# A change to a kernel

A Trainium2 kernel in raw Bass. Each change is traced through the code before it is run; then its result is given, and at the end why.

## The inputs

From the reference program:

~~~python
D_MODEL = 1024
BATCH = 1
SEQ = 256
DEPTH = 2
LRU_WIDTH = 512
LRU_BLOCKS = 8
LRU_BLOCK = LRU_WIDTH // LRU_BLOCKS
LRU_C = 8.0
CONV_WIDTH = 4
RWKV_HEADS = 8
RWKV_HEAD = 64
RWKV_WIDTH = RWKV_HEADS * RWKV_HEAD
W_LORA = 64
A_LORA = 64
G_LORA = 128
LN_X_EPS = 1e-5 * RWKV_HEAD
MLSTM_HEADS = 8
MLSTM_HEAD = 128
MLSTM_WIDTH = MLSTM_HEADS * MLSTM_HEAD
MLSTM_CHUNK = 128
D_FF = 2816
N_EXPERTS = 8
TOP_K = 2
EXPERT_BLOCK = 256
RMS_EPS = 1e-6
EVEN_IN = 2 * LRU_WIDTH + 3 * RWKV_WIDTH + W_LORA + A_LORA + G_LORA
ODD_IN = 2 * MLSTM_WIDTH + 2 * MLSTM_HEADS
kernel_name = 'hybrid_rglru_rwkv7_mlstm_moe'
~~~

The reference program's inputs, by name, type and shape:

~~~text
x: float32 [1, 256, 1024]
l0_norm_mix: float32 [1024]
l0_w_in: float32 [1024, 2816]
l0_conv_w: float32 [4, 512]
l0_conv_b: float32 [512]
l0_gate_a_w: float32 [8, 64, 64]
l0_gate_a_b: float32 [512]
l0_gate_x_w: float32 [8, 64, 64]
l0_gate_x_b: float32 [512]
l0_lru_lambda: float32 [512]
l0_shift_mu: float32 [1792]
l0_w0: float32 [512]
l0_w_up: float32 [64, 512]
l0_a0: float32 [512]
l0_a_up: float32 [64, 512]
l0_g_up: float32 [128, 512]
l0_k_k: float32 [512]
l0_k_a: float32 [512]
l0_r_k: float32 [8, 64]
l0_ln_x_w: float32 [512]
l0_ln_x_b: float32 [512]
l0_w_out: float32 [1024, 1024]
l0_norm_ffn: float32 [1024]
l0_ffn_w1: float32 [1024, 2816]
l0_ffn_w3: float32 [1024, 2816]
l0_ffn_w2: float32 [2816, 1024]
l1_norm_mix: float32 [1024]
l1_w_in: float32 [1024, 2064]
l1_conv_w: float32 [4, 1024]
l1_conv_b: float32 [1024]
l1_wq: float32 [8, 128, 128]
l1_wk: float32 [8, 128, 128]
l1_wv: float32 [8, 128, 128]
l1_ig_b: float32 [8]
l1_fg_b: float32 [8]
l1_mh_norm_w: float32 [1024]
l1_w_out: float32 [1024, 1024]
l1_norm_ffn: float32 [1024]
l1_router: float32 [1024, 8]
l1_moe_w1: float32 [8, 1024, 2816]
l1_moe_w3: float32 [8, 1024, 2816]
l1_moe_w2: float32 [8, 2816, 1024]
final_norm: float32 [1024]
~~~

## The kernel

This version passes the check below. Parts that the changes do not touch are left out, as marked.

~~~python
from contextlib import ExitStack
import numpy as np
import concourse.bass as bass
from concourse import mybir
ALU = mybir.AluOpType
ACT = mybir.ActivationFunctionType
AX = mybir.AxisListType
F32 = mybir.dt.float32
I32 = mybir.dt.int32
U32 = mybir.dt.uint32
U8 = mybir.dt.uint8
P = 128
T = 256
D = 1024
KD = D // P
CH = T // P
# ... lines 17 to 23 left out
E = 8
# ... lines 25 to 29 left out
SLOTS = 96
PASSES = -(-T // SLOTS)
HALF = F // 2
QN = HALF // 4
NB = QN // 32
STAGES = 2 * E
UNITS = STAGES * KD
PAIRED = E * NB
USLOTS = 10
# ... lines 39 to 54 left out
EPS, MEAN_D, ONES, BLK, IDENT, BLKM, SU, FLOOR, IOTA, ROWS = [2 * (i > 0) + P * (i - (i > 0)) for i in range(10)]
# ... lines 56 to 62 left out
def constants():
    s, t = np.arange(P)[:, None], np.arange(P)[None, :]
    c = np.zeros((P, NCONST), np.float32)
    c[:, IDENT:IDENT + P] = s == t
# ... lines 67 to 98 left out
    first = np.concatenate([(s // 2 == t // 2) & (s % 2 == 0) & (t % 2 == 1), low[:, 0] > 0], 1).astype(np.uint8)
    return c, first
def hybrid_rglru_rwkv7_mlstm_moe(nc, A, out):
    ctx = ExitStack()
    with ctx:
# ... lines 104 to 108 left out
        W = sb("W", [P, 3 * REG + D])
# ... lines 110 to 114 left out
        S = sb("S", [P, SLOT9 + 8 * QN])
# ... lines 116 to 120 left out
        ps = ctx.enter_context(nc.psum_tensor("ps", [P, 8, 512], F32))
# ... lines 122 to 128 left out
        def con(at, rows=slice(0, P), n=P):
            return cf[rows, at:at + n]
# ... lines 131 to 243 left out
        SG = view(S, take(E * T), "p (e t) -> p e t", e=E, t=T)
        OH = view(S, take(CH * E * SLOTS), "p (c e s) -> p c e s", c=CH, e=E, s=SLOTS)
        xtok = xn[:, :, :].rearrange("p (c k) t -> p c (k t)", c=CH)
# ... lines 247 to 249 left out
        xmv = SG[:, :, :].rearrange("p (c e) t -> p c (e t)", c=CH)
        landed, turned = SG[:, 0:3, :].rearrange("p e t -> p (e t)"), SG[:, 3:6, :].rearrange("p e t -> p (e t)")
# ... lines 252 to 257 left out
        w2t = [W[:, at1 + 2 * D * i:at1 + 2 * D * (i + 1)] for i in range(4)] + [S[:, at:at + 2 * D] for at in (PAIR4, PAIR5, PAIR6)]
        w2t += [x[:, :, :].rearrange("p k t -> p (k t)")]
        at1 += 2 * D * 4
        ye = W[:, at1:at1 + D]
# ... lines 262 to 265 left out
        LAST = UNITS - KD
        wrow = slots[LAST % USLOTS][:, 0:D]
        yback = [slots[(LAST - 2 + a) % USLOTS][:, D * c:D * (c + 1)] for a in range(2) for c in range(CH)]
        fsum, ftot, frec = misc[:, 88:92], misc[:, 92:94], misc[:, 94:96]
        junk = hidT[:, :, :, :].rearrange("p b t n -> p (b t n)")[:, 0:2048].rearrange("p (c n) -> p c n", c=4)
# ... lines 271 to 288 left out
        in_x, in_con, in_late = sem("in_x"), sem("in_con"), sem("in_late")
        in_d = [sem(f"in_d{i}") for i in range(7)] + [in_x]
        in_win = in_d[0:7]
# ... lines 292 to 294 left out
        U_BASE, D_BASE = [4, 4, 3, 1, 1, 1, 1, 0, 0, 3], 1
        in_xm, in_z, in_qkv, in_wo1, in_rt, in_wrt = sem("in_xm"), sem("in_z"), sem("in_qkv"), sem("in_wo1"), sem("in_rt"), sem("in_wrt")
# ... lines 297 to 301 left out
        sq_done, mean_done, root_done, xn_done = sem("sq_done"), sem("mean_done"), sem("root_done"), sem("xn_done")
# ... lines 303 to 306 left out
        z_done, sg_done, am_done, a_done, g_done, g_out, cum_done, e_done = [sem(n) for n in
            ("z_done", "sg_done", "am_done", "a_done", "g_done", "g_out", "cum_done", "e_done")]
# ... lines 309 to 335 left out
            ("xm_out", "z_out", "conv1", "xc_done", "qkv_done", "qk_out", "kv_out")]
        kq_done, dlog_done, exp_done, sT_done, nd_done, nd_out = [sem(n) for n in
            ("kq_done", "dlog_done", "exp_done", "sT_done", "nd_done", "nd_out")]
        rden_done, rms_done, yt_done, ytr_done, y1_done = [sem(n) for n in
            ("rden_done", "rms_done", "yt_done", "ytr_done", "y1_done")]
        wrt_done, parts_out, ms_out = sem("wrt_done"), sem("parts_out"), sem("ms_out")
        lg_done, tk_done, tk_out, rt_exp_in, rt_exp, sel_done, pos_done, count_out, slots_done, flag_done = [sem(n) for n in
            ("lg_done", "tk_done", "tk_out", "rt_exp_in", "rt_exp", "sel_done", "pos_done", "count_out", "slots_done", "flag_done")]
        count_done = sem("count_done")
        oh_done, ohg_done, sgt_done, sg_out = [sem(n) for n in ("oh_done", "ohg_done", "sgt_done", "sg_out")]
        m_u, m_silu, m_hid, m_ht, m_d, m_yout, m_sc, m_add, m_gather, m_xg = [sem(n) for n in
            ("m_u", "m_silu", "m_hid", "m_ht", "m_d", "m_yout", "m_sc", "m_add", "m_gather", "m_xg")]
        pool_io, g_in, y_sent = sem("pool_io"), sem("g_in"), sem("y_sent")
        pos_shifted, PS0 = flag_done, 1
        xs_done, XS0 = lam_exp, 1
        y_half, YH0 = xt_init, 1
        in_wf, WF0 = in_wo0, 16
# ... lines 353 to 358 stand in the diff
        def unit_in(n, u):
            s = unit_slot(n, u)
            before = U_BASE[s]
            for m in range(n):
                before += len([v for v in range(UNITS) if unit_slot(m, v) == s])
            return 16 * (before + u // (OVER_SLOTS if n else USLOTS) + 1)
        def pair_slot(n, v):
            return v % (OVER_PAIRS if n else DSLOTS)
        def pair_in(n, v):
            s = pair_slot(n, v)
# ... lines 369 to 374 stand in the diff
        def xgs(n):
            return 0 if n == 0 else 20 * n - 16
        def sgs(n):
            return 0 if n == 0 else 4 * n - 3
        def tiles(n, g):
            return (0, 2) if n == 0 and g // 2 in SMALL else (0, 1, 2)
        def hids(n, g):
            return sum(len(tiles(m, i)) for m in range(n) for i in range(STAGES)) + sum(len(tiles(n, i)) for i in range(g))
        def yts(n):
            return 0 if n == 0 else (E + 1) * n - 1
        def gins(e):
            return sum(16 * len(tiles(0, 2 * i)) for i in range(1, e + 1))
        def sents(e):
            return sum(16 if i in SMALL else 32 for i in range(e))
        SQ = {"mix0": 0, "ffn0": 1, "mix1": 2, "ffn1": 3, "final": 4}
        def pairs_behind(g, k):
            e, turns = (g - 1) // 2, {}
            if g in (0, STAGES - 1):
# ... lines 393 to 408 left out
        def half(i):
            return slice(HD * i, HD * i + HD)
# ... lines 411 to 414 left out
        TA, TB = slice(0, P), slice(P, 2 * P)
        @block.sync
        def _(sp):
# ... lines 418 to 453 left out
            sp.dma_start(wgt, A["wgt"].rearrange("p (k n) -> p k n", k=KD)).then_inc(in_rt, 16)
# ... lines 455 to 463 left out
            sp.wait_ge(in_m, IM0 + 16)
            for h in range(8):
                sp.dma_start(m_all[:, h, :], m_rows[h:h + 1, :].broadcast_to([P, T])).then_inc(in_m, 16)
            u13 = A["moe13"].rearrange("(u p) n -> u p n", p=P)
            u2 = A["moe2"].rearrange("(u p) n -> u p n", p=P)
            expert = {}
            def read_experts():
                for p in range(1, E):
                    expert[p] = sp.value_load(chosen_expert[0:1, p:p + 1], min_val=1, max_val=E - 1)
            def chosen_rows(src, p, i, n):
                at = sp.snap(expert[p] * n + i, min_val=n, max_val=E * n - 1)
                return src[bass.ds(at, 1)].rearrange("u p n -> (u p) n")
            def load_u(n, u):
                p, i = divmod(u, 2 * KD)
                src = chosen_rows(u13, p, i, 2 * KD) if p else u13[u]
                sp.dma_start(w13[unit_slot(n, u)], src.rearrange("p (w q n) -> p w q n", w=2, q=4)).then_inc(in_u[unit_slot(n, u)], 16)
# ... lines 480 to 485 stand in the diff
                if u + ahead < UNITS:
                    sp.wait_ge(m_u, UNITS * n + u + 1)
                    load_u(n, u + ahead)
            def refill_up(n, g):
                for k in range(KD):
                    refill_unit(n, g * KD + k)
            def refill_down(n, pair):
                ahead = OVER_PAIRS if n else DSLOTS
                if pair + ahead < PAIRED:
                    sp.wait_ge(m_d, PAIRED * n + pair + 1)
                    load_d(n, pair + ahead)
            def first_refills():
                for g in range(STAGES):
                    for k in range(KD):
                        refill_unit(0, g * KD + k)
                        if g * KD + k == KD + 2:
                            sp.wait_ge(ix_done, IX0 + 1)
                            load_d(0, 6)
                        for e, p in pairs_behind(g, k):
                            if NB * e + p + DSLOTS < NB * (E - 1):
                                refill_down(0, NB * e + p)
                for pair in range(NB * (E - 1) - DSLOTS, PAIRED - DSLOTS):
                    refill_down(0, pair)
                sp.wait_ge(m_u, LAST + 1)
                sp.dma_start(wrow, A["wf"].broadcast_to([P, D])).then_inc(in_wf, 16)
            def refills(n):
                refill_up(n, 0)
                for e in range(E):
                    refill_up(n, 2 * e + 1)
                    for p in range(5):
                        refill_down(n, NB * e + p)
                    if e < E - 1:
                        refill_up(n, 2 * e + 2)
                    for p in range(5, NB):
                        refill_down(n, NB * e + p)
# ... lines 521 to 546 left out
            first_refills()
            with sp.If(over != 0):
                sp.wait_ge(in_wf, WF0 + 16)
                for n in range(1, PASSES):
                    read_experts()
                    sp.wait_ge(m_u, UNITS * n)
                    for i in range(OVER_SLOTS):
                        load_u(n, i)
                    sp.wait_ge(m_d, NB * E * n)
                    for v in range(OVER_PAIRS):
                        load_d(n, v)
                    if n == 1:
                        sp.wait_ge(m_add, adds(1, 0))
                        sp.wait_ge(pool_io, 16 * 11)
                        for c in range(CH):
                            sp.dma_start(xback[:, c, :], x_rows[1 + P * c:1 + P * (c + 1), :]).then_inc(in_xr, 16)
                    refills(n)
# ... lines 564 to 570 stand in the diff
        def _(pool):
            n = [0]
            def step(ins):
                n[0] += 1
                ins.then_inc(pool_seq, 1)
                pool.wait_ge(pool_seq, n[0])
            nc.gpsimd.memset(lxp[:, :, 0:3], 0.0).then_inc(zeroed, 1)
            pool.wait_ge(in_late, 48)
            pool.wait_ge(proj, 1)
            nc.gpsimd.tensor_copy(XX[:, :, :, :, :].rearrange("p q x j t -> p (q x j) t"),
                                  con(EYE, n=L).unsqueeze(1).broadcast_to([P, 32, L])).then_inc(xt_init, 1)
            pool.wait_ge(e_done, 2)
            pool.wait_ge(ops_done, 1)
            for src, dst in ((Bm, Bs), (Kt, Ks)):
                nc.gpsimd.tensor_tensor(dst.rearrange("p j (c t) -> p (j c) t", c=NC), src[:, :, :].rearrange("p j (c t) -> p (j c) t", c=NC),
                                        DSC.rearrange("p j c -> p (j c)").unsqueeze(2).broadcast_to([P, 4 * NC, L]), ALU.mult).then_inc(scaled, 1)
            pool.wait_ge(m_raw, 2)
# ... lines 588 to 614 left out
            for e in range(E - 1):
                pool.wait_ge(m_yout, e + 1)
                nc.gpsimd.indirect_dma_start(y_rows.rearrange("r (h n) -> (r h) n", h=2), bass.IndirectOffsetOnAxis(ap=sidx[:, 0, e:e + 1], axis=0),
                                             ye[:, 0:512], None, bounds_check=2 * YROWS - 1, oob_is_err=False).then_inc(y_sent, 16)
                if e not in SMALL:
                    nc.gpsimd.indirect_dma_start(y_rows.rearrange("r (h n) -> (r h) n", h=4), bass.IndirectOffsetOnAxis(ap=sidx[:, 1, e:e + 1], axis=0),
                                                 ye[:, 512:768], None, bounds_check=4 * YROWS - 1, oob_is_err=False).then_inc(y_sent, 16)
# ... lines 622 to 629 left out
        def _(pe):
            def mm(o, l, r, start, stop, **kw):
                return nc.tensor.matmul(o, l, r, start=start, stop=stop, **kw)
# ... lines 633 to 636 left out
            def drained(turn):
                kind, i = TURNS[turn]
# ... lines 639 to 644 left out
            def project(turn):
                i = TURNS[turn][1]
# ... lines 647 to 649 left out
                if turn >= 4:
                    drained(turn - 4)
                for u in range(2):
                    for k in range(KD):
                        if i == 2 and u == 0:
                            pe.wait_ge(xn_done, k + 1)
                        ins = mm(ps[:, turn % 4, u * T:(u + 1) * T], win[b][:, k, c0 + u * P:c0 + (u + 1) * P],
                                 xn[:, k, :], k == 0, k == KD - 1)
                ins.then_inc(proj, 1)
            def lru_gate(turn):
                i = TURNS[turn][1]
                drained(turn - 4)
                for u in range(2):
                    j = 2 * (i % 2) + u
                    ins = mm(ps[:, turn % 4, u * T:(u + 1) * T], (gate_a, gate_x)[i // 2][:, j, :], xc0[:, j, :], True, True)
                ins.then_inc(lgate, 1)
            def pair(i):
# ... lines 667 to 672 left out
                for j in range(4):
                    for u in range(2):
                        for par in range(2):
                            h, c = half(par), 2 * c2 + u
                            t = slice(c * L, (c + 1) * L)
# ... lines 678 to 683 left out
            def transposed(i, src):
                for c in range(CH):
                    for j in range(4):
                        ins = nc.tensor.transpose(ps[:, 4 + (2 * i + c) % 4, j * P:(j + 1) * P], src[:, j, c * P:(c + 1) * P], con(IDENT))
                    ins.then_inc(tr_done, 1)
            for half_k in range(2):
                pe.wait_ge((in_win[0], in_win2)[half_k], 16)
                for u in range(2):
                    for k in range(4 * half_k, 4 * half_k + 4):
                        pe.wait_ge(xw_done, k + 1)
                        ins = mm(ps[:, 0, u * T:(u + 1) * T], win[0][:, k, u * P:(u + 1) * P], xwa[:, k, :],
                                 k == 0 and u == 0, k == KD - 1, skip_group_check=True)
# ... lines 696 to 744 left out
            for turn in range(10, 14):
                lru_gate(turn)
# ... lines 747 to 778 left out
            def cols(c2, j):
                return slice(c2 * T + j * L, c2 * T + (j + 1) * L)
            def values_in(c2):
                for j in range(4):
                    for u in range(2):
                        for par in range(2):
                            ins = mm(ps[half(u), par, cols(c2, j)], NR[half(u), 2 * c2 + par, j, 0, :], Vt[half(u), c2, j, half(par)],
                                     c2 == 0 and j == 0, c2 == 0 and u == 0, skip_group_check=True)
                return ins
            def values_state(c):
                c2, u = divmod(c, 2)
                for j in range(4):
                    for par in range(2):
                        mm(ps[half(par), 4 + u, cols(c2, j)], Ktk[half(u), c2, j, half(par)], Vt[half(u), c2, j, half(par)],
                           c2 == 0 and j == 0, False, skip_group_check=True)
            def values_out(u):
                for c2 in range(CH):
                    for j in range(4):
                        for par in range(2):
                            mm(ps[half(par), 6 + u, cols(c2, j)], Vt[half(u), c2, j, half(par)], NR[half(u), 2 * c2 + par, j, 1, :],
                               c2 == 0 and j == 0, False, skip_group_check=True)
# ... lines 800 to 804 left out
            for c in range(NC):
                c2, u = divmod(c, 2)
                hu = half(u)
                if c:
                    pe.wait_ge(st_out, c)
                    for j in range(4):
                        for par in range(2):
                            h = half(par)
                            ins = mm(ps[hu, par, cols(c2, j)], AR[h, j, c, 0, :], ST[h, c - 1, j, :], False, True, skip_group_check=True)
                    ins.then_inc(nv_done, 1)
                    for j in range(4):
                        for par in range(2):
                            h = half(par)
                            mm(ps[h, 6 + u, cols(c2, j)], ST[h, c - 1, j, :], AR[h, j, c, 1, :], False, False, skip_group_check=True)
# ... lines 819 to 826 left out
                if c < NC - 1:
                    for j in range(4):
                        for par in range(2):
                            ins = mm(ps[half(par), 4 + u, cols(c2, j)], Bt[hu, c2, j, half(par)], U[hu, c2, par, j, :], False, True, skip_group_check=True)
# ... lines 831 to 833 left out
                for j in range(4):
                    for par in range(2):
                        ins = mm(ps[half(par), 6 + u, cols(c2, j)], U[hu, c2, par, j, :], RBt[hu, 2 * c2 + par, j, :], False, True, skip_group_check=True)
                ins.then_inc(y_done, 1)
            def project_out(w, ds, ks):
                for d in ds:
                    for k in ks:
                        ins = mm(ps[:, d // 2, (d % 2) * T:(d % 2 + 1) * T], w[:, k, d * P:(d + 1) * P],
                                 xn[:, k, :], k == 0 and d % 2 == 0, k == KD - 1, skip_group_check=True)
# ... lines 843 to 860 left out
            def up_unscaled(f):
                pe.wait_ge(in_f13[0], 16)
                for k in range(KD):
                    pe.wait_ge(xw_done, KD + k + 1)
                    for a in range(2):
                        ins = mm(ps[:, 4 + f, a * T:(a + 1) * T], f13[0][:, a, k, f * P:(f + 1) * P], xw0[:, k, :],
                                 k == 0 and a == 0, k == KD - 1, skip_group_check=True)
                ins.then_inc(up_done, 1)
            def product(q, r, first, weights, moving):
                sides, kn = weights.shape[1], weights.shape[2]
                for a in range(sides):
                    for k in range(kn):
                        ins = mm(ps[:, region(q, r), a * P:(a + 1) * P], weights[:, a, k, :], moving[:, k, :],
                                 first and a == 0 and k == 0, k == kn - 1, skip_group_check=True)
                ins.then_inc(prod, 1)
            def up_pair(p):
# ... lines 877 to 879 left out
                if p == 1:
                    pe.wait_ge(root_done, 2)
                    pe.wait_ge(xn_done, KD + 4)
# ... lines 883 to 905 left out
            def down_pair(d):
# ... lines 907 to 912 left out
                for i in range(NPAIR):
                    if i == NPAIR - 1:
                        pe.wait_ge(hid_done, NPAIR)
                    ins = mm(ps[:, region(q, 0), TA], raw[:, 0, i, TA], hs[:, i, 0, :], i == 0, i == NPAIR - 1, skip_group_check=True)
# ... lines 917 to 936 left out
            def project_unscaled(i):
                for k in range(KD):
                    pe.wait_ge(xw_done, 2 * KD + k + 1)
                    for u in range(2):
                        ins = mm(ps[:, 6 + i, u * T:(u + 1) * T], wxm[:, k, (2 * i + u) * P:(2 * i + u + 1) * P], xw1[:, k, :],
                                 k == 0 and u == 0, k == KD - 1, skip_group_check=True)
# ... lines 943 to 947 left out
            pe.wait_ge(in_rt, 16)
            for k in range(KD):
                pe.wait_ge(xn_done, 2 * KD + k + 1)
# ... lines 951 to 953 left out
            for i in range(2, 8):
# ... lines 955 to 957 left out
                if i == 5:
                    pe.wait_ge(rows_done, 1)
                    for n, (r, c) in enumerate(((8, 0), (8, 1), (4, 0), (3, 0), (3, 1))):
                        ins = nc.tensor.transpose(ps[:, 5, 8 * n:8 * n + 8], row[:, r, c * P:(c + 1) * P], cf[0:8, IDENT:IDENT + 8])
# ... lines 962 to 1008 left out
            def channels(h):
# ... lines 1010 to 1014 left out
                for c in range(CH):
                    ins = nc.tensor.transpose(ps[:, 4 + (h + 2) % 4, c * P:(c + 1) * P], yt[:, h, c, :], con(IDENT))
# ... lines 1017 to 1037 left out
            for turn, (square, k) in enumerate([(0, k) for k in range(6)] + [(1, k) for k in range(6)] + [(0, 6), (0, 7), (1, 6), (1, 7)]):
                g = slice(32 * (turn % 4), 32 * (turn % 4) + 32)
                if square:
                    pe.wait_ge(sq_done, 3 * KD + k + 1)
                    ins = mm(ps[g, 0, 0:T], con(MEANS, n=32), sq2[:, k, :], turn < 4, turn >= 12)
                else:
                    pe.wait_ge(res_done, 16 + max(k + 1, 2))
                    ins = mm(ps[g, 0, 0:T], wrt[:, k, :], x[:, k, :], turn < 4, turn >= 12)
            ins.then_inc(mean_done, 1)
            def tokens(i):
                for c in range(CH):
                    for k in range(4):
                        ins = nc.tensor.transpose(ps[:, 4 + 2 * i + c, k * P:(k + 1) * P], x[:, 4 * i + k, c * P:(c + 1) * P], con(IDENT))
# ... lines 1051 to 1064 left out
            def gather_first(j):
# ... lines 1066 to 1070 left out
                for k in (2 * j, 2 * j + 1):
                    for c in range(CH):
                        ins = mm(ps[:, 6 + j % 2, (k % 2) * SLOTS:(k % 2 + 1) * SLOTS],
                                 xtok[:, c, k * P:(k + 1) * P], OH[:, c, 0, :], c == 0, c == 1)
# ... lines 1075 to 1098 left out
            def slot_rows():
                pe.wait_ge(oh_done, 2)
                for bank, b0, b1 in ((6, 0, 512), (7, 512, E * SLOTS)):
                    for c in range(CH):
                        ins = mm(ps[:, bank, 0:b1 - b0], con(ONES), OH[:, c, :, :].rearrange("p e s -> p (e s)")[:, b0:b1], c == 0, c == 1)
                ins.then_inc(rr_done, 1)
            def scatter_matrices(n):
                pe.wait_ge(ohg_done, n + 1)
                if n == 0:
                    for c in range(CH):
                        ins = nc.tensor.transpose(ps[:, 7, T + c * P:T + (c + 1) * P], OHg[:, E - 1, c, :], con(IDENT))
                    ins.then_inc(sgt_done, 1)
                    return
                for i in range(4):
                    if i >= 2:
                        pe.wait_ge(sg_out, sgs(n) + i - 1)
                    for u in range(2):
# ... lines 1116 to 1140 stand in the diff
                e = g // 2
                if g >= 4 and g % 2 == 0 and n:
                    pe.wait_ge(m_add, adds(n, e - 1))
                if n == 0 and g == 0:
                    pe.wait_ge(count_out, 1)
                if n == 0 and g >= 2 and g % 2 == 0:
                    pe.wait_ge(xg_done, XG0 + e)
                if n and g in (0, 2, 8):
                    pe.wait_ge(m_xg, xgs(n) + {0: 4, 2: 12, 8: 20}[g])
                before = (n, g - 1) if g else (n - 1, STAGES - 1)
                for k in range(KD):
                    u = g * KD + k
                    pe.wait_ge(in_u[unit_slot(n, u)], unit_in(n, u))
                    rows = xg_over[:, e] if n else xg[:, (e + 1) % 2]
                    if n == 0 and g == 0:
                        pe.wait_ge(m_xg, k // 2 + 1)
                    for t in tiles(n, g):
                        if k == 0 and (n or g):
                            pe.wait_ge(m_hid, hids(*before) + (tiles(*before).index(t) + 1 if t in tiles(*before) else 0))
# ... lines 1160 to 1162 left out
                                         w13[unit_slot(n, u)][:, w, q, :], k == 0, k == KD - 1)
                    ins.then_inc(m_u, 1)
                    if n == 0 and g == 0 and k < 2:
                        gather_first(k + 2)
                    for e2, p in pairs_behind(g, k) if n == 0 else ():
                        down(0, e2, p)
            def down(n, e, p):
                if p == 0:
                    pe.wait_ge(m_ht, hids(n, 2 * e + 1))
                    if n or e:
                        pe.wait_ge(m_yout, yts(n) + e)
                    if n == 0 and e == 0:
                        pe.wait_ge(ix_done, IX0 + 1)
                        pe.wait_ge(sg_out, 1)
                if p == 5:
                    pe.wait_ge(m_ht, hids(n, 2 * e + 2))
                v = NB * e + p
# ... lines 1180 to 1185 stand in the diff
                            for g in range(4):
                                ins = mm(ps[32 * g:32 * g + 32, 7, 0:T], hidT[:, h, 1, 32 * b:32 * b + 32], w2p[:, u, T * g:T * (g + 1)],
                                         p == 0 and u == 0, p == NB - 1 and u == 1, skip_group_check=True)
                        continue
                    for g in range(4):
                        i, odd = divmod(g, 2)
                        u, t = (odd, 1) if turn == 2 else (turn, 2 * odd)
                        h, b = divmod(2 * p + u, NB)
                        ins = mm(ps[32 * g:32 * g + 32, 6 + turn // 2, :], hidT[:, h, t, 32 * b:32 * b + 32],
                                 w2p[:, u, 512 * i:512 * (i + 1)], p == 0 and turn != 1, p == NB - 1 and turn != 0,
                                 skip_group_check=True)
                ins.then_inc(m_d, 1)
            def first_experts():
                slot_rows()
                scatter_matrices(0)
# ... lines 1201 to 1206 stand in the diff
            def experts(n):
                gather(n, 0)
                up(n, 0)
                scatter_matrices(n)
                gather(n, 1)
                up(n, 1)
                gather(n, 2)
                pe.wait_ge(m_xg, xgs(n) + 20)
                for p in range(5):
                    down(n, 0, p)
                for e in range(E):
                    if e < E - 1:
                        up(n, 2 * e + 2)
                    for p in range(5, NB):
                        down(n, e, p)
                    if e < E - 1:
# ... lines 1223 to 1235 left out
            with pe.If(over != 0):
                for n in range(1, PASSES):
                    pe.wait_ge(m_add, adds(n, 0))
                    experts(n)
        @block.scalar
        def _(act):
            n = [0]
            def step(ins):
                n[0] += 1
                ins.then_inc(act_seq, 1)
                act.wait_ge(act_seq, n[0])
# ... lines 1247 to 1251 left out
            def norm_squares(ready, squares=xn):
                for k in range(KD):
                    ready(k)
                    A_(squares[:, k, :], x[:, k, :], ACT.Square).then_inc(sq_done, 1)
            def norm_root(i, bank):
                A_(misc[:, 86:87], con(EPS, n=1), ACT.Sqrt)
                act.wait_ge(mean_done, i + 1)
                if i:
                    act.wait_ge(xn_done, KD * min(i, 3))
# ... lines 1261 to 1283 left out
            A_(tmp[:, :, :], kk[:, :, :], ACT.Square).then_inc(kk_sq, 1)
# ... lines 1285 to 1294 left out
            A_(Ep[:, :, :, :], Ep[:, :, :, :], ACT.Exp, scale=-DECAY).then_inc(e_done, 1)
            A_(DSC, DSC, ACT.Exp, scale=-DECAY).then_inc(e_done, 1)
# ... lines 1297 to 1358 left out
            A_(y0f[:, :, :], y1f[:, :, :], ACT.Square).then_inc(ln_sq, 1)
# ... lines 1360 to 1375 left out
            for d in range(ND):
                act.wait_ge(prod, prods(NPAIR + d, P1))
                A_(u1[:, TA], ps[:, region(NPAIR + d, 0), TA], ACT.Copy).then_inc(u1_out, 1)
                for k in (2 * d, 2 * d + 1):
                    act.wait_ge(res_done, 8 + k + 1)
                    A_(sq1[:, k, :], x[:, k, :], ACT.Square).then_inc(sq_done, 1)
# ... lines 1382 to 1415 left out
            def head_root(i):
                act.wait_ge(rden_done, i + 1)
                for h in (2 * i, 2 * i + 1):
                    for c in range(CH):
                        ins = A_(yt[:, h, c, :], hr[:, h, c, 0:P], ACT.Square, scale=rden[:, h, c:c + 1], accum_out=ssq[:, h, c:c + 1])
# ... lines 1421 to 1428 left out
            def tokens_out(i):
                for c in range(CH):
                    act.wait_ge(tk_done, 2 * i + c + 1)
                    A_(xtok[:, c, 512 * i:512 * (i + 1)], ps[:, 4 + 2 * i + c, :], ACT.Copy).then_inc(tk_out, 1)
# ... lines 1433 to 1436 left out
            def gathered(n, i):
                e0, e1 = GATHERS[i]
                for k in range(KD):
                    if i == 0:
                        act.wait_ge(m_gather, xgs(n) + k // 2 + 1)
                        src = ps[:, k // 2 if n else 6 + k // 2 % 2, (k % 2) * (e1 - e0) * SLOTS:(k % 2 + 1) * (e1 - e0) * SLOTS]
                    else:
                        act.wait_ge(m_gather, xgs(n) + 4 + 8 * (i - 1) + k + 1)
                        src = ps[:, 6 + k % 2, 0:(e1 - e0) * SLOTS]
                    ins = A_(xg_over[:, e0:e1, k, :] if n else xg[:, 1:2, k, :], src.rearrange("p (e s) -> p e s", e=e1 - e0), ACT.Copy, scale=col("moe_norm" if i else "l1_norm_ffn", k))
                    if i or k % 2:
                        ins.then_inc(m_xg, 1)
            def scatter_matrices(n):
                for i in range(4):
                    act.wait_ge(sgt_done, sgs(n) + i + 1)
                    A_(SG[:, 2 * i:2 * i + 2, :].rearrange("p e t -> p (e t)"), ps[:, 6 + i % 2, :], ACT.Copy).then_inc(sg_out, 1)
            def gate(n, g):
                act.wait_ge(m_u, KD * (STAGES * n + g + 1))
                for j, t in enumerate(tiles(n, g)):
                    i = hids(n, g) + j
                    if i >= 2:
                        act.wait_ge(m_hid, i - 1)
                    A_(sil[:, i % 2, :], ps[:, 2 * t, 0:QN], ACT.Silu).then_inc(m_silu, 1)
            def expert_out(n, e):
                act.wait_ge(m_d, NB * (E * n + e + 1))
                if n == 0:
                    if e:
                        act.wait_ge(y_sent, sents(e))
                    if e in SMALL:
                        A_(ye[:, 0:512], ps[:, 6, :], ACT.Copy).then_inc(m_yout, 1)
                    else:
                        A_(ye[:, 0:512], ps[:, 6, :], ACT.Copy)
                        A_(ye[:, 512:768], ps[:, 7, 0:T], ACT.Copy).then_inc(m_yout, 1)
                    return
                act.wait_ge(m_sc, adds(n, e))
                for i in range(2):
                    for b2 in range(1 if e == E - 1 else 2):
                        ins = A_(ye[64 * b2:64 * b2 + 64, 512 * i:512 * (i + 1)], ps[64 * i:64 * i + 64, 6 + b2, :], ACT.Copy)
# ... lines 1475 to 1495 left out
            for c in range(CH):
                ins = A_(xmv[:, c, :].rearrange("p (i k d) -> p i k d", i=4, k=KD), xtok[:, c, :].rearrange("p (i d k) -> p i k d", i=4, k=KD),
                   ACT.Copy, scale=rt[:, 6, 4 + c:5 + c])
                ins.then_inc(xs_done, 1)
            act.wait_ge(flag_done, 1)
            over = act.value_load(flag[0:1, 0:1], min_val=0, max_val=1)
            experts(0)
            with act.If(over != 0):
                for turn in range(1, PASSES):
                    expert_out(turn - 1, E - 1)
                    if turn == 1:
                        act.wait_ge(in_xr, XR0 + 32)
                        for c in range(CH):
                            A_(xsc[:, c, :].rearrange("p (i d k) -> p i k d", i=4, k=KD), xback[:, c, :].rearrange("p (i k d) -> p i k d", i=4, k=KD),
                               ACT.Copy).then_inc(xs_done, 1)
                    experts(turn)
                expert_out(PASSES - 1, E - 1)
                act.wait_ge(m_sc, adds(PASSES, 0))
# ... lines 1514 to 1521 stand in the diff
        @block.vector
        def _(dve):
            V = nc.vector
            n = {}
            def step(ins, s=dve_seq):
                n[s.name] = n.get(s.name, 0) + 1
                ins.then_inc(s, 1)
                dve.wait_ge(s, n[s.name])
            def log1p_exp(y, s, s2, acc, top, out_scale, out):
                step(V.tensor_scalar(s, y, 2.0, None, ALU.add))
                step(V.reciprocal(s, s))
                step(V.tensor_tensor(s, y, s, ALU.mult))
                step(V.tensor_tensor(s2, s, s, ALU.mult))
                step(V.tensor_scalar(acc, s2, 1.0 / 17, None, ALU.mult))
                for d in (15, 13, 11, 9, 7, 5, 3):
                    step(V.scalar_tensor_tensor(acc, acc, 1.0 / d, s2, ALU.add, ALU.mult))
# ... lines 1538 to 1543 left out
            def normed(i, name, dst):
                if i > 2:
                    inverse_root(i)
                for k in range(KD):
                    V.scalar_tensor_tensor(dst[:, k, :], x[:, k, :], col(name, k), rs[:, :], ALU.mult, ALU.mult).then_inc(xn_done, 1)
# ... lines 1549 to 1556 left out
            for k0, got_x in ((0, in_x), (4, in_x2)):
# ... lines 1558 to 1560 left out
                for k in ((2,), (4, 6))[k0 // 4]:
                    dve.wait_ge(sq_done, k + 2)
# ... lines 1563 to 1613 left out
            dve.wait_ge(e_done, 1)
# ... lines 1615 to 1625 left out
            def pair(i):
                c2, kind = divmod(i, 3)
                dve.wait_ge(pair_done, i + 1)
                for par in range(2):
                    q, src = 2 * c2 + par, ps[:, 4 + 2 * (i % 2) + par, :]
                    wide = src.rearrange("p (j a t) -> p j a t", j=4, a=2)
                    narrow = src[:, 0:T].rearrange("p (j t) -> p j t", j=4)
                    if kind == 0:
                        ins = V.tensor_tensor(NR[:, q].rearrange("p j a t -> p j (a t)"), src.rearrange("p (j n) -> p j n", j=4),
# ... lines 1635 to 1712 left out
            for i in range(2):
                j0 = slice(2 * i, 2 * i + 2)
# ... lines 1715 to 1721 left out
            def residual(k0, done, count, weight=None, dst=None, squares=None):
                def squares_added(k):
                    dve.wait_ge(sq_done, KD + k0 + k + 2)
                    step(V.tensor_tensor(squares[:, 0:2, :], squares[:, 0:2, :], squares[:, k:k + 2, :], ALU.add))
                for d in range(4):
                    dve.wait_ge(done, count(d))
# ... lines 1728 to 1770 left out
            for f in range(2):
# ... lines 1772 to 1774 left out
                if f == 0:
                    normed(1, "l0_norm_ffn", xn)
                    dve.wait_ge(xn_done, 2 * KD)
# ... lines 1778 to 1815 left out
            def squares_added(k):
                dve.wait_ge(sq_done, 2 * KD + k + 2)
# ... lines 1818 to 1863 left out
            for c in range(CH):
                o = slice(c * P, (c + 1) * P)
# ... lines 1866 to 1906 left out
            def denominators(i):
                hs = slice(2 * i, 2 * i + 2)
# ... lines 1909 to 1912 left out
            def normalised(i):
                hs = slice(2 * i, 2 * i + 2)
# ... lines 1915 to 2038 left out
            def slots():
# ... lines 2040 to 2056 left out
                dve.wait_ge(sgt_done, 1)
                dve.wait_ge(pool_io, 16 * 7)
                V.tensor_copy(SG[:, E - 2, :], ps[:, 7, T:2 * T]).then_inc(sg_out, 1)
                step(V.tensor_scalar(vrow[:, 0:21], tok4[:, 0:21], 0.0, 8.0 * T, ALU.is_equal, ALU.mult))
                step(V.tensor_scalar(tok4, tok4, 4.0, con(QUARTER, n=1), ALU.mult, ALU.add))
                V.tensor_copy(gidx[:, 21:24], tok4[:, 21:24])
                V.tensor_tensor(gidx[:, 0:21], tok4[:, 0:21], vrow[:, 0:21], ALU.add).then_inc(ix_done, 1)
            def gathered(e):
                dve.wait_ge(g_in, gins(e))
                for b in tiles(0, 2 * e):
                    ins = V.transpose(turned[:, T * b:T * (b + 1)], landed[:, T * b:T * (b + 1)])
                step(ins)
                w0 = VECS["moe_norm"]
                for b in tiles(0, 2 * e):
                    ins = V.tensor_tensor(xg[:, (e + 1) % 2, :, 32 * b:32 * b + 32], turned[:, T * b:T * (b + 1)].rearrange("p (k s) -> p k s", k=KD),
                                          vec[:, w0:w0 + KD].unsqueeze(2).broadcast_to([P, KD, 32]), ALU.mult)
                ins.then_inc(xg_done, 1)
# ... lines 2074 to 2082 stand in the diff
                    V.tensor_copy(ye[64:128, 512 * i:512 * (i + 1)], ps[64 * i:64 * i + 64, 7, :]).then_inc(y_half, 1)
            def hidden(n, g):
                e, h = divmod(g, 2)
                for j, t in enumerate(tiles(n, g)):
                    i = hids(n, g) + j
                    dve.wait_ge(m_silu, i + 1)
                    if i:
                        dve.wait_ge(m_ht, i)
                    V.tensor_tensor(hid, sil[:, i % 2, :], ps[:, 2 * t + 1, 0:QN], ALU.mult).then_inc(m_hid, 1)
                    dve.wait_ge(m_hid, i + 1)
                    if t == 0:
                        if g == 0:
                            dve.wait_ge(sgt_done, sgs(n + 1))
                        if g >= 2:
                            dve.wait_ge(m_d, NB * (E * n + e - 1) + (NB if h else 6))
                    V.transpose(hidT[:, h, t, :], hid).then_inc(m_ht, 1)
            def experts(n):
                hidden(n, 0)
                if n == 0:
                    slots()
                if n == 0:
                    gathered(1)
                hidden(n, 1)
                if n == 0:
                    gathered(2)
                for e in range(E):
                    if e < E - 1:
                        hidden(n, 2 * e + 2)
                        hidden(n, 2 * e + 3)
                        if n == 0 and e + 3 < E:
                            gathered(e + 3)
                        if n:
                            for c in range(CH):
                                add(n, e, c)
                    elif n == 0:
                        dve.wait_ge(pool_io, 16 * 11)
# ... lines 2119 to 2130 stand in the diff
            experts(0)
            with dve.If(over != 0):
                dve.wait_ge(xs_done, XS0 + CH)
                for turn in range(1, PASSES):
                    added(turn - 1)
                    V.tensor_scalar(rt[:, 14:16, :], rt[:, 14:16, :], -float(SLOTS), None, ALU.add).then_inc(pos_shifted, 1)
                    dve.wait_ge(pos_shifted, PS0 + turn)
                    gather_matrices(range(0, 1), False)
                    gather_matrices(range(1, E), False)
                    scatter_rows(range(E), ROWS)
                    experts(turn)
                dve.wait_ge(m_sc, adds(PASSES, 0))
# ... lines 2143 to 2159 stand in the diff
            total(1)
            scaled(0, 1)
            inverse(1)
            scaled(1, 0)
            scaled(1, 1)
def inputs_of(i):
    def a(name):
        return np.asarray(i[name])
    o = {}
    o["xT"] = np.ascontiguousarray(a("x")[0].T)
    vecs = np.zeros((P, NV), np.float32)
    for name, at in VECS.items():
        if name == "moe_norm":
            v = a("l1_norm_ffn").reshape(P, KD)
        else:
            v = a(name).reshape(-1, P).T
        vecs[:, at:at + v.shape[1]] = v
# ... lines 2177 to 2206 left out
    w2 = a("l1_moe_w2").reshape(E, 4, 2, NB, 32, D).transpose(0, 2, 3, 1, 4, 5)
    o["moe2"] = np.ascontiguousarray(w2.reshape(PAIRED, 2, P, D).transpose(0, 2, 1, 3)).reshape(PAIRED * P, 2 * D)
# ... lines 2209 to 2220 left out
~~~

## The check

Each version is built for the chip and then run in the instruction-level simulator with its race detector on. The run must end, and the outputs must be finite and agree with the reference within bounds. A version can fail by a data race, a semaphore race, a deadlock, NaN or inf, wrong values, a read of memory that it has not written, or a refusal by the build. The simulator fills memory that was never written with NaN and refuses most reads of bytes that still belong to an earlier tile. The race detector takes semaphore waits and drains, with what follows from them, as order. Queue order serves between TensorE's matmuls and transposes, except in the row-tile case below; on another engine it does not order a compute instruction's write after an earlier compute instruction's read, whatever the distance. It also counts as data races, when nothing orders them, two engines on one PSUM bank and 32-partition quadrant, reads included; two matmuls from different row tiles of one tiling mode into one bank and quadrant; and two Pool instructions in which different Q7 cores both read or both write the same 16 partitions, the cores being counted from each operand's start partition. A wait on an engine's compute instruction covers its earlier compute instructions. Most reads of SBUF or PSUM bytes last written under another tensor's name are refused, padding included.

## Change 1, to the kernel above

~~~diff
--- before.py
+++ after.py
@@ -353,6 +353,7 @@
         rr_done, RR0 = z_done, 1
         ix_done, IX0 = sp4_done, 1
         xg_done, XG0 = omm_done, 3
+        y_sum, YS0 = e_done, 2
         ADDS = 4
         def unit_slot(n, u):
             return u % (OVER_SLOTS if n else USLOTS)
@@ -369,6 +370,8 @@
             before = D_BASE
             for m in range(n):
                 before += len([i for i in range(PAIRED) if pair_slot(m, i) == s])
+            if n and s == pair_slot(0, PAIRED - 1):
+                before += 1
             return 16 * (before + v // (OVER_PAIRS if n else DSLOTS) + 1)
         def adds(n, e):
             return 0 if n == 0 else ADDS + (2 * E + 2) * (n - 1) + 2 * e
@@ -480,6 +483,11 @@
             def load_d(n, v):
                 p, i = divmod(v, NB)
                 src = chosen_rows(u2, p, i, NB) if p else u2[v]
+                if n == 0 and v == PAIRED - 1:
+                    for u in range(2):
+                        o = slice(D * u, D * (u + 1))
+                        sp.dma_start(w2t[pair_slot(n, v)][:, o], src[:, o]).then_inc(in_d[pair_slot(n, v)], 16)
+                    return
                 sp.dma_start(w2t[pair_slot(n, v)], src).then_inc(in_d[pair_slot(n, v)], 16)
             def refill_unit(n, u):
                 ahead = OVER_SLOTS if n else USLOTS
@@ -564,7 +572,7 @@
                 sp.wait_ge(m_u, UNITS * PASSES)
                 sp.dma_start(wrow, A["wf"].broadcast_to([P, D])).then_inc(in_wf, 16)
             for c, i in ((0, 0), (0, 1), (1, 0), (1, 1)):
-                sp.wait_ge(xn_done, 3 * KD + 4 + 2 * c + i + 1)
+                sp.wait_ge(xn_done, 3 * KD + 2 * c + i + 1)
                 sp.dma_start(out[c * P:(c + 1) * P, 512 * i:512 * (i + 1)], xtok[:, c, 512 * i:512 * (i + 1)]).then_inc(stored, 16)
             sp.wait_ge(stored, 16 * 4)
         @block.gpsimd
@@ -1116,25 +1124,29 @@
                         for c in range(CH):
                             ins = nc.tensor.transpose(ps[:, 6 + i % 2, u * T + c * P:u * T + (c + 1) * P], OHg[:, 2 * i + u, c, :], con(IDENT))
                     ins.then_inc(sgt_done, 1)
+            def residual_in(c):
+                for i in range(2):
+                    mm(ps[:, 2 * c + i, :], con(IDENT), xtok[:, c, 512 * i:512 * (i + 1)], True, False, skip_group_check=True)
             def scatter(n, e, c):
                 if n == 0:
                     if c == 0:
-                        pe.wait_ge(m_hid, hids(0, STAGES))
                         pe.wait_ge(m_yout, E)
                     for i in range(2):
                         h = half(i)
-                        mm(ps[:, 2 * c + i, :], SG[h, E - 2, c * P:(c + 1) * P], ye[h, 0:512], True, True).then_inc(m_sc, 1)
+                        mm(ps[:, 2 * c + i, :], SG[h, E - 2, c * P:(c + 1) * P], ye[h, 0:512], False, True, skip_group_check=True).then_inc(m_sc, 1)
                     return
                 if e == E - 1:
                     pe.wait_ge(m_add, adds(n, e))
                 elif c == 0:
                     pe.wait_ge(m_yout, yts(n) + e + 1)
                 pe.wait_ge(m_hid, hids(n, min(2 * e + 3, STAGES - 1)) + 1 + c)
+                if e == E - 1:
+                    residual_in(c)
                 for i in range(2):
                     if e == E - 1 and c == 0:
                         pe.wait_ge(m_yout, yts(n) + e + i + 1)
                         pe.wait_ge(y_half, YH0 + 2 * n + i - 1)
-                    ins = mm(ps[:, 2 * c + i, :], SG[:, e, c * P:(c + 1) * P], ye[:, 512 * i:512 * (i + 1)], True, True)
+                    ins = mm(ps[:, 2 * c + i, :], SG[:, e, c * P:(c + 1) * P], ye[:, 512 * i:512 * (i + 1)], e < E - 1, True, skip_group_check=True)
                     if i or e == E - 1:
                         ins.then_inc(m_sc, 1)
             def up(n, g):
@@ -1180,6 +1192,8 @@
                 pe.wait_ge(in_d[pair_slot(n, v)], pair_in(n, v))
                 w2p = w2t[pair_slot(n, v)].rearrange("p (u n) -> p u n", u=2)
                 for turn in range(2 if n == 0 and e in SMALL else 3):
+                    if turn == 1 and n == 0 and v == PAIRED - 1:
+                        pe.wait_ge(in_d[pair_slot(n, v)], pair_in(n, v) + 16)
                     if turn == 2 and n == 0 and e < E - 1:
                         for u in range(2):
                             h, b = divmod(2 * p + u, NB)
@@ -1201,6 +1215,11 @@
                 for g in range(1, STAGES):
                     up(0, g)
                 for p in range(NB):
+                    if p == NB - 1:
+                        pe.wait_ge(m_hid, hids(0, STAGES))
+                        pe.wait_ge(y_sum, YS0 + 1)
+                        for c in range(CH):
+                            residual_in(c)
                     down(0, E - 1, p)
                 for c in range(CH):
                     scatter(0, E - 1, c)
@@ -1514,8 +1533,8 @@
             A_(misc[:, 86:87], con(EPS, n=1), ACT.Sqrt)
             expert_out(0, E - 1)
             for c, i in ((0, 0), (0, 1), (1, 0), (1, 1)):
-                act.wait_ge(xn_done, 3 * KD + 2 * c + i + 1)
-                A_(junk[:, 2 * c + i, :], xtok[:, c, 512 * i:512 * (i + 1)], ACT.Square, accum_out=fsum[:, 2 * c + i:2 * c + i + 1]).then_inc(sq_done, 1)
+                act.wait_ge(m_sc, adds(0, E - 1) + 2 * c + i + 1)
+                A_(junk[:, 2 * c + i, :], ps[:, 2 * c + i, :], ACT.Square, accum_out=fsum[:, 2 * c + i:2 * c + i + 1]).then_inc(sq_done, 1)
                 if c:
                     act.wait_ge(sum_done, 4 + i)
                     A_(frec[:, i:i + 1], ftot[:, i:i + 1], ACT.Sqrt, scale=1.0 / D, bias=con(EPS, n=1)).then_inc(root_done, 1)
@@ -2074,9 +2093,6 @@
             def add(n, e, c):
                 dve.wait_ge(m_sc, adds(n, e) + c + 1)
                 V.tensor_tensor(xtok[:, c, :], xtok[:, c, :], ps[:, 2 * c:2 * c + 2, :].rearrange("p b n -> p (b n)"), ALU.add).then_inc(m_add, 1)
-            def add_half(first, c, i, done):
-                dve.wait_ge(m_sc, first + 2 * c + i + 1)
-                return V.tensor_tensor(xtok[:, c, 512 * i:512 * (i + 1)], xtok[:, c, 512 * i:512 * (i + 1)], ps[:, 2 * c + i, :], ALU.add).then_inc(done, 1)
             def last_out(n):
                 dve.wait_ge(m_d, NB * E * (n + 1))
                 for i in range(2):
@@ -2119,12 +2135,15 @@
                         for a in range(2):
                             for c in range(CH):
                                 ins = V.scalar_tensor_tensor(xtok[:, c, :], yback[2 * a + c], rt[:, 7, 2 * a + c:2 * a + c + 1], xtok[:, c, :], ALU.mult, ALU.add)
-                            step(ins)
+                            if a == 0:
+                                step(ins)
+                        ins.then_inc(y_sum, 1)
                 if n:
                     last_out(n)
             def added(n):
                 for c, i in ((0, 0), (0, 1), (1, 0), (1, 1)):
-                    add_half(adds(n, E - 1), c, i, m_add)
+                    dve.wait_ge(m_sc, adds(n, E - 1) + 2 * c + i + 1)
+                    V.tensor_copy(xtok[:, c, 512 * i:512 * (i + 1)], ps[:, 2 * c + i, :]).then_inc(m_add, 1)
                 dve.wait_ge(m_add, adds(n + 1, 0))
             dve.wait_ge(flag_done, 1)
             over = dve.value_load(flag[0:1, 0:1], min_val=0, max_val=1)
@@ -2143,17 +2162,14 @@
                 dve.wait_ge(in_wf, WF0 + 32)
             def scaled(c, i):
                 o = slice(512 * i, 512 * (i + 1))
-                V.scalar_tensor_tensor(xtok[:, c, o], xtok[:, c, o], frec[:, c:c + 1], wrow[:, o], ALU.mult, ALU.mult).then_inc(xn_done, 1)
+                V.scalar_tensor_tensor(xtok[:, c, o], ps[:, 2 * c + i, :], frec[:, c:c + 1], wrow[:, o], ALU.mult, ALU.mult).then_inc(xn_done, 1)
             def total(c):
                 dve.wait_ge(sq_done, 4 * KD + 2 * c + 2)
                 V.tensor_tensor(ftot[:, c:c + 1], fsum[:, 2 * c:2 * c + 1], fsum[:, 2 * c + 1:2 * c + 2], ALU.add).then_inc(sum_done, 1)
             def inverse(c):
                 dve.wait_ge(root_done, 5 + c)
                 step(V.reciprocal(frec[:, c:c + 1], frec[:, c:c + 1]))
-            for c, i in ((0, 0), (0, 1), (1, 0)):
-                add_half(adds(0, E - 1), c, i, xn_done)
             total(0)
-            add_half(adds(0, E - 1), 1, 1, xn_done)
             dve.wait_ge(in_wf, WF0 + 16)
             inverse(0)
             scaled(0, 0)
~~~

### Trace

1. The hunks in order.
- Names: `y_sum, YS0 = e_done, 2` reuses a semaphore.
- `pair_in`: for `n >= 1`, one extra count on the slot of pair `PAIRED - 1`.
- `load_d`: pair `PAIRED - 1` of pass 0 becomes two DMAs of D columns, both on `in_d[slot]`.
- Store: the `xn_done` thresholds drop by 4.
- `residual_in` and `scatter`: identity matmuls of `xtok` into banks 0 to 3, with the scatter now accumulating there.
- `down`: a second `in_d` wait at `turn == 1` for the last pair.
- `first_experts`: waits on `m_hid` and `y_sum`, then `residual_in`, before the last pair.
- ACT: the squares read PSUM after `m_sc`.
- DVE: `add_half` goes, `y_sum` is incremented, `added` becomes a copy, `scaled` reads PSUM, and the four final adds go.

2. Constants. From `moe2`, each pair row has 2 * D = 2048 columns. F is 2816 (`D_FF`), so HALF = 1408, QN = 352, NB = 11 and PAIRED = 88. The last pair is v = 87, p = 10 of expert 7. `w2t` lists 4 + 3 + 1 = 8 buffers and `in_d` has 8 entries; the line that sets DSLOTS is left out. With 8 slots, v = 87 lies in slot 7, on `in_x`, and `pair_in(0, 87)` = 16 * (1 + 10 + 1) = 192. A different slot count would change only these numbers.

3. Is `y_sum` sound? The printed increments of `e_done` are two, from the ACT `Exp` instructions, waited for early by Pool and DVE. DVE adds the third after the last yback sum, long after those waits. PE waits for 3. The last sum is behind the first pair of sums by `step(ins)` for a = 0, and a wait on it covers the earlier DVE instructions. Both halves of `xtok` are therefore finished before `residual_in` reads them. This closes on `pe.wait_ge(y_sum, YS0 + 1)`, as far as the printed increments go.

4. Can that wait deadlock? DVE reaches the sums after hidden stage 15, which needs `m_d` >= 11 * 6 + 11 = 77, the end of expert 6. PE has issued those downs before expert 7's p = 10. Pool's printed scatters run `for e in range(E - 1)`, so they need `m_yout` up to 7, which comes from expert 6. The yback gathers themselves are in left-out lines. Nothing printed makes the sum wait for pair 87.

5. PSUM accumulation. `residual_in` writes banks 0, 1, 2 and 3 over all 128 partitions and 512 columns with start True, and the later matmuls have start False. The Trainium skill (PSUM) says the first matmul clears and then sets the bits, and a later one adds where they are set. In pass 0, `m_hid >= hids(0, STAGES)` frees banks 0 to 5 of the gate and hidden reads, since each hidden instruction follows its `m_silu`. The intervening `down` of expert 7 writes bank 6. The seed survives.

6. Are the K = 64 scatter matmuls unordered with the K = 128 residual matmuls? Between them PE waits `m_yout >= E`. ACT sends that after `m_d >= 88`, which is incremented by the last down matmul, issued after `residual_in`. A wait on that instruction covers the earlier ones, so the chain orders them. i = 0 and i = 1 use different banks. Closed.

7. Final readers. ACT squares bank 2c+i after `m_sc >= 2c+i+1`, and each pass 0 scatter increments once. `root_done` 5 comes after ACT has read banks 0, 1 and 2, so DVE's `scaled(0, 0)` and `scaled(0, 1)` on banks 0 and 1 meet ACT only at bank 3. `scaled(1, 0)` and `scaled(1, 1)` follow `inverse(1)` and `root_done` 6, after ACT's bank 3 read. Only one tensor input is in PSUM in each `scalar_tensor_tensor`; `xtok` and `wrow` are SBUF. Writes to `xtok` come after PE's reads through `m_sc`, ACT and `root_done`. `xn_done` rises 25, 26, 27, 28 in the order (0,0), (0,1), (1,0), (1,1), matching the stores. Closed.

8. Overflow passes. The last expert of pass n waits `m_add >= adds(n, 7)`, so every earlier add has landed in `xtok` before `residual_in(c)`; the `m_hid` wait with `+ 1 + c` frees banks 2c and 2c+1. `added` copies the complete sum, still with four `m_add` increments. `m_sc` still counts 14 + 4 = 18 per pass. Closed.

9. Split load. SP runs, for u = 0 and then u = 1:
`sp.dma_start(w2t[pair_slot(n, v)][:, o], src[:, o]).then_inc(in_d[pair_slot(n, v)], 16)`.
No wait stands between the two. With the semaphore at 176 beforehand, the total after both is 208. PE waits `pair_in` = 192, runs turn 0, then waits 208 before turn 1. Expert 7 takes two turns: its pass 0 output uses only `ye[:, 0:512]`. By `(turn, 2 * odd)`, turn 0 reads `w2p[:, 0]`, the first DMA's bytes, and turn 1 reads `w2p[:, 1]`, the second's.

10. Does 192 mean the first half has landed? Both DMAs are issued by SP, back to back, into 128 partitions, and may be in flight together. The Trainium skill (DMA: Bandwidth & Descriptors) states that each engine posts its own +1, that completion is not FIFO per issuing engine, and that with two DMAs in flight on one semaphore a wait for the first's count can be met by early increments of the second. Eight engines finished with both halves give 16 while the other eight have finished neither. So 192 is reachable from a mixture of the two DMAs' increments.

11. Does another wait rescue it? PE's other waits before this pair are `m_hid`, `y_sum` and, at p = 0 and 5, `m_ht` and `m_yout`; none depends on the first half-load alone. SP's loads of pair 87 are gated by `m_d` on the slot's previous user, pair 79 with eight slots. That orders the slot's overwrite, not the two halves with each other. The wait for 208 is sound but comes after turn 0's matmuls have read `w2p[:, 0]`. The neighbouring scheme differs: each other `in_d` or `in_u` wait follows one load per refill of that slot, and the two-DMA `y_sent` case is waited for as a sum of 32.

12. Weighing. Accumulation, banks, counts and the final readers close. The fault is the intermediate wait at `pair_in(0, 87)`, which increments of either unordered half-load can meet. It holds on every run, since the split load always occurs in pass 0. The unordered read of the first half is the same fault seen as data, but the first thing broken is the meaning of the wait. The forecast is a semaphore race on that `in_d` slot.

Verdict before the run: it fails with a semaphore race (chance of passing: 10 in 100).

### Result

The version failed with a semaphore race.

~~~text
SemaphoreRace: PE (I-11907) waits for semaphore $100 in_x >= 192, which can be met by SP (I-1745) (incremented it to 192) and also by SP (I-1750) (incremented it to 208): on hardware the wait may pass after either.
~~~

## Trying a fix

Step 10 found it: SP I-1745 and I-1750 are the two half-loads, raising `in_x` to 192 and 208, and PE I-11907 is the turn 0 wait for 192. The second half must start only after the first has landed, so SP has to wait between them.

~~~diff
--- before.py
+++ after.py
@@ -487,4 +487,6 @@
                     for u in range(2):
                         o = slice(D * u, D * (u + 1))
+                        if u:
+                            sp.wait_ge(in_d[pair_slot(n, v)], pair_in(n, v))
                         sp.dma_start(w2t[pair_slot(n, v)][:, o], src[:, o]).then_inc(in_d[pair_slot(n, v)], 16)
                     return
~~~

The increment to 208 now follows those that make up 192, so the wait before turn 0 counts the first half alone. Totals and `pair_in` stay unchanged. SP waits only for its own DMA, already issued, so no cycle arises. The remaining risk is a second fault that this one hid, in the PSUM accumulation, the final readers, or left-out users of `in_x` or `e_done`; those printed orders look closed. Chance of passing: 85 in 100.

The patched version passed the check.

The pass confirms that, with SP's wait at `pair_in(n, v)` between the halves, PE's wait for the first is sound to the checker; the patched version was not run on a chip. The patch cures the race with more order than needed. "The second half must start only after the first has landed" is false: a semaphore of its own would do. The overlap of the two halves is given up, and SP's later `wrow` load also queues behind the wait.

## Why change 1 failed

The deciding rule is in the Trainium skill's DMA page: each engine posts its own +1 and completion is not FIFO per issuing engine, so an intermediate count over two DMAs in flight names neither. Before the change, one load per refill of the slot protected these lines, and the next load of the slot came only after `m_d` showed its user done. A chip could be harmed: turn 0 could multiply by pair 79's old weights (not run).

The trace in hindsight. The forecast was right. Step 10 decided it, from step 9's counts; the message confirms them and `in_x`, and so bears out step 2's slot for pair 87, for which the DSLOTS line is left out. Step 11: "PE's other waits before this pair are `m_hid`, `y_sum`" and the `m_ht` and `m_yout` waits omits printed ones, such as the `in_d` waits of pairs 77 to 86 and the `in_u` waits in `up`. None covers pair 87's first half, so the conclusion stands. Step 9's two turns for expert 7 rest on `SMALL`, whose definition is left out; a third turn would not change the race. The patched version's pass supports the closures in steps 3 to 7 for the checker only. It supports step 8 only if the check's inputs take the overflow branch, which is not shown.

To carry over. When one load is split into two DMAs so that its first half can be used early, check that each half has its own semaphore or that the second is issued only after a wait for the first, because an intermediate count on a shared one does not identify which of two DMAs in flight landed.
